# A change to a kernel

A Trainium2 kernel in Tile. Each change is traced through the code before it is run; then its result is given, and at the end why.

## The inputs

From the reference program:

~~~python
D_MODEL = 1024
BATCH = 1
SEQ = 512
DEPTH = 1
MEM_LEN = 256
HG_HEADS = 4
HG_KEY_DIM = 128
HG_VAL_DIM = 128
HG_KW = HG_HEADS * HG_KEY_DIM
HG_VW = HG_HEADS * HG_VAL_DIM
HG_CHUNK = 64
ATT_Q_HEADS = 8
ATT_KV_HEADS = 2
ATT_GROUP = ATT_Q_HEADS // ATT_KV_HEADS
ATT_HEAD_DIM = 64
ATT_QW = ATT_Q_HEADS * ATT_HEAD_DIM
ATT_KVW = ATT_KV_HEADS * ATT_HEAD_DIM
WINDOW = 128
ATT_BLOCK = 128
ROPE_THETA = 500000.0
ROT_DIM = ATT_HEAD_DIM // 4
MEM_HEADS = 4
MEM_HEAD_DIM = D_MODEL // MEM_HEADS
D_FF = 2816
CONV_WIDTH = 3
NORM_EPS = 1e-6
IN_SPLITS = (HG_KW, HG_KW, HG_KW, HG_VW, HG_VW, ATT_QW, ATT_KVW, ATT_KVW, D_MODEL, D_MODEL)
IN_COLS = sum(IN_SPLITS)
SPLIT_IDX = [int(c) for c in np.cumsum(IN_SPLITS)[:-1]]
DEPTH_2 = 2
N_EVEN = (DEPTH_2 + 1) // 2
N_ODD = DEPTH_2 // 2
POOL_WINDOWS = (2, 4, 8, 16)
POOL_GROUPS = len(POOL_WINDOWS)
POOL_DIM = D_MODEL // 2
POOL_GROUP_DIM = POOL_DIM // POOL_GROUPS
MLA_HEADS = 8
QK_NOPE_DIM = D_MODEL // 16
Q_BLOCK = 128
def setup_inputs(seed=0):
    out = dict(first_inputs(seed))
    for name, value in second_inputs(seed + 1).items():
        if name != "x":
            out[name + "_2"] = value
    return out
def setup_inputs(seed=0):
    import zlib
    import numpy as np
    out = dict(_drawn_inputs(seed))
    spreads = {}
    factors = {'norm_mix': 3.517,
     'hg_norm': 5.359,
     'attn_sink': 64.0,
     'norm_mem': 8.0,
     'norm_mem_kv': 8.0,
     'norm_ffn': 2.682,
     'conv_b': 7.71,
     'a_q_a_norm_2': 8.0,
     'a_kv_a_norm_2': 5.766,
     'a_q_head_norm_2': 8.0,
     'a_k_head_norm_2': 8.0,
     'ffn2_norm_2': 7.688,
     'a_pool_scale_2': 7.448}
    for name, (base, spread) in spreads.items():
        noise = np.random.default_rng([zlib.crc32(name.encode()), seed]).standard_normal(out[name].shape)
        drawn = base * np.exp(spread * noise) if base else spread * noise
        out[name] = __import__('jax').numpy.asarray(drawn.astype(out[name].dtype))
    for name, factor in factors.items():
        out[name] = (out[name] * factor).astype(out[name].dtype)
    return out
~~~

## The kernel

This version passes the check below. Parts that the changes do not touch are left out, as marked.

~~~python
from contextlib import ExitStack
import numpy as np
import concourse.bass as bass
import concourse.tile as tile
from concourse import mybir
from concourse._compat import with_exitstack
F32 = mybir.dt.float32
F32R = mybir.dt.float32r
U8 = mybir.dt.uint8
I32 = mybir.dt.int32
AF = mybir.ActivationFunctionType
ALU = mybir.AluOpType
AX = mybir.AxisListType
S = 512
D = 1024
M = 256
NF = 22
HF = NF // 2
EPS = 1e-6
BIG = 3.0e38
TINY = 2.0 ** -60
LEVELS = (32, 16, 8, 4, 2, 1)
PCOLS = {}
# ... lines 24 to 33 left out
NPAR = _n
CCOLS = {}
# ... lines 36 to 39 left out
NCST = _n
NMSK = 32 * 5
def ts(i, n=128):
    return slice(i * n, (i + 1) * n)
@with_exitstack
def two_blocks(ctx: ExitStack, tc: tile.TileContext, a: dict, out: bass.AP, upto=99):
    nc = tc.nc
    one = ctx.enter_context(tc.tile_pool(name="one", bufs=1))
    wp = ctx.enter_context(tc.tile_pool(name="wp", bufs=3))
    tp = ctx.enter_context(tc.tile_pool(name="tp", bufs=3))
    phase = [one]
    def slot(tag, shape=(128, 512), dt=F32, pool=None):
        return (pool or one).tile(list(shape), dt, tag=tag, name=tag)
    def mslot(i):
        return phase[0].tile([128, 520], F32, tag=f"s{i}", name=f"s{i}")
    def tmp(n=512, dt=F32):
        return tp.tile([128, 520], dt, tag="tmp", name="tmp")[:, :n]
    def ctmp(n=512):
        return phase[0].tile([128, 512], F32, tag="ctmp", name="ctmp", bufs=3)[:, :n]
    pcount = [0]
    banks = [None, 0]
    def set_banks(**bufs):
        if banks[0] is not None:
            banks[0].__exit__(None, None, None)
        banks[0] = tc.tile_pool(name="pp", bufs=1, space=bass.MemoryType.PSUM, reuse_waits="tile")
        banks[1] = banks[0].__enter__()
        banks.append(bufs)
    ctx.callback(lambda: banks[0].__exit__(None, None, None))
    def bank(tag):
        bufs = banks[-1]
        tag = tag if tag in bufs else "pc" if "pc" in bufs else "pg"
        return banks[1].tile([128, 512], F32, tag=tag, name=tag, bufs=bufs[tag])
    def psum():
        return bank("pg")
    def cpsum():
        return bank("pc")
    def npsum():
        return bank("pn")
    def opsum():
        return bank("po")
    par = one.tile([128, NPAR], F32, name="par")
    cst = one.tile([128, NCST], F32, name="cst")
    msk = one.tile([128, NMSK], U8, name="msk")
    nc.sync.dma_start(par, a["par"])
    x = [one.tile([128, 512], F32, name=f"x{c}") for c in range(8)]
    def P(name, i, n=1):
        o = PCOLS[name] + i
        return par[:, o:o + n]
    def C(name, n, i=0):
        o = CCOLS[name] + i
        return cst[:, o:o + n]
# ... lines 91 to 93 left out
    def weights(src, n, view=None):
        extra[1] += 1
        if extra[0] is not None and extra[1] % 5 >= 3:
            pool, sfx, bufs = extra[0], "x", 2
        else:
            pool, sfx, bufs = wp, "", 3
        wr = pool.tile([128, 1024], F32, tag="wr" + sfx, name="wr", bufs=bufs + (sfx == ""))
        wh = pool.tile([128, 1024], F32R, tag="wh" + sfx, name="wh", bufs=bufs)
        wl = pool.tile([128, 1024], F32R, tag="wl" + sfx, name="wl", bufs=bufs)
        nc.sync.dma_start(wr[:, :n] if view is None else view(wr[:, :n]), src)
        nc.scalar.copy(wh[:, :n], wr[:, :n])
        nc.vector.tensor_tensor(wl[:, :n], wr[:, :n], wh[:, :n].bitcast(F32), ALU.subtract)
        return wh, wl
    def mm3(ps, lh, ll, rh, rl, first, last):
        nc.tensor.matmul(ps, lh, rh, start=first, stop=False)
        nc.tensor.matmul(ps, lh, rl, start=False, stop=False)
        nc.tensor.matmul(ps, ll, rh, start=False, stop=last)
    def split(src, ht, lt):
        nc.scalar.copy(ht, src)
        nc.vector.tensor_tensor(lt, src, ht.bitcast(F32), ALU.subtract)
    def split_g(src, g, ht, lt):
        nc.scalar.activation(ht, src, AF.Copy, scale=g)
        nc.vector.scalar_tensor_tensor(lt, src, g, ht.bitcast(F32), ALU.mult, ALU.subtract)
    def unit(w, n, kc, cols=128):
        return weights(w[n], kc * cols, lambda t: t.rearrange("p (k m) -> p k m", k=kc))
    def project(w, n, kc, ah, al, ps=None, cols=128, w0=None):
        wh, wl = unit(w, n, kc, cols) if w0 is None else w0
        ps = psum() if ps is None else ps
        for k in range(kc):
            mm3(ps, wh[:, ts(k, cols)], wl[:, ts(k, cols)], ah[k], al[k], k == 0, k == kc - 1)
        return ps
    def project2(w, n, kc, ah, al):
        wh, wl = weights(w[n:n + 2].rearrange("n p k m -> p n k m"), 2 * kc * 128,
                         lambda t: t.rearrange("p (n k m) -> p n k m", n=2, k=kc))
        res = []
        for j in range(2):
            ps = psum()
            for k in range(kc):
                o = ts(j * kc + k)
                mm3(ps, wh[:, o], wl[:, o], ah[k], al[k], k == 0, k == kc - 1)
            res.append(ps)
        return res
    class Acc:
        def __init__(self, tag):
            self.t = (phase[0] if tag == "acc2" else one).tile([128, 512], F32, tag=tag, name=tag, bufs=1)
            self.n = 0
        def add(self, src, scale=1.0, last=False, n=512, eng=None):
            if self.n == 0:
                nc.scalar.activation(self.t[:, :n], src, AF.Square, scale=scale)
            else:
                q = tmp(n)
                nc.scalar.activation(q, src, AF.Square, scale=scale)
                (nc.vector if last else eng or nc.gpsimd).tensor_tensor(self.t[:, :n], self.t[:, :n], q, ALU.add)
            self.n += 1
    def keep(n=4):
        keep.i = (keep.i + 1) % 8
        return one.tile([128, 8], F32, tag=f"kp{keep.i}", name="kp")[:, :n]
    keep.i = 0
    def small(n=8):
        return tp.tile([128, 16], F32, tag="sm", name="sm", bufs=12)[:, :n]
    mhalf = one.tile([128, 8], F32, name="mhalf")
    nc.vector.memset(mhalf, -0.5)
    def colsum(src, nt=4, rows=128, ps=None, o=0):
        r = rows if isinstance(rows, slice) else slice(0, rows)
        ps = npsum() if ps is None else ps
        for i in range(nt):
            nc.tensor.matmul(ps[:, o + i:o + i + 1], src[r, ts(i)], ones[r, 0:1], start=True, stop=True)
        return ps
    def rsqrt(ms, n):
        r = keep(n)
        nc.gpsimd.tensor_tensor(r, ms, mhalf[:, :n], ALU.pow)
        return r
    def rstd(src, width, nt=4, rows=128):
        ps = colsum(src, nt, rows)
        ms = small(nt)
        nc.vector.tensor_scalar(ms, ps[:, :nt], 1.0 / width, EPS, ALU.mult, ALU.add)
        return rsqrt(ms, nt)
    def spread_ps(col, nt=4):
        ps = npsum()
        for i in range(nt):
            nc.tensor.matmul(ps[:, ts(i)], col[:, i:i + 1].to_broadcast([128, 128]), ident, start=True, stop=True)
        return ps
    def spread(col, nt=4, tag="rb"):
        ps = spread_ps(col, nt)
        pool, bufs = (one, 2) if tag == "rb" else (phase[0], 1)
        rb = pool.tile([128, 512], F32, tag=tag, name=tag, bufs=bufs)[:, :nt * 128]
        nc.scalar.copy(rb, ps[:, :nt * 128])
        return rb
    xh = [None] * 8
    xl = [None] * 8
    def xtiles(c):
        xh[c] = slot(f"xh{c}", dt=F32R)
        xl[c] = slot(f"xl{c}", dt=F32R)
    class Prep:
        def __init__(self, gain, i0=0):
            self.gain, self.i0 = gain, i0
            self.acc = Acc("acc")
        def operand(self, c):
            xtiles(c)
            split_g(x[c], P(self.gain, self.i0 + c), xh[c], xl[c])
        def __call__(self, c):
            self.operand(c)
            self.acc.add(x[c], last=c == 7)
        def finish_col(self):
            self.col = rstd(self.acc.t, D)
        def finish_row(self):
            self.rb = spread(self.col)
    def hslot(i):
        return slot(f"hh{i}", dt=F32R), slot(f"hl{i}", dt=F32R)
    def residual(ps, c, rb=None, f=1.0):
        if rb is None:
            nc.vector.tensor_tensor(x[c], x[c], ps, ALU.add)
        else:
            t = tmp()
            nc.vector.scalar_tensor_tensor(t, ps, f, rb, ALU.mult, ALU.mult)
            nc.vector.tensor_tensor(x[c], x[c], t, ALU.add)
    def ffn(prep, gate, up, goff, uoff, wd, factor, nxt, conv=False):
        for half in range(2):
            hh, hl = [], []
            for j in range(HF):
                n = half * HF + j
                pg = project(gate, goff + n, 8, xh, xl)
                if n == 0:
                    prep.finish_col()
                pu = project(up, uoff + n, 8, xh, xl)
                if n == 0:
                    prep.finish_row()
                rb = prep.rb
                if conv:
                    g = tmp(514)
                    nc.gpsimd.memset(g[:, 0:1], 0.0)
                    nc.gpsimd.memset(g[:, 513:514], 0.0)
                    nc.vector.tensor_tensor(g[:, 1:513], pg, rb, ALU.mult)
                    y = ctmp()
                    nc.scalar.activation(y, g[:, 0:512], AF.Identity, scale=P("conv_w", n), bias=P("conv_b", n))
                    for k in (1, 2):
                        nc.vector.scalar_tensor_tensor(
                            y, g[:, k:k + 512], P("conv_w", 22 * k + n), y, ALU.mult, ALU.add)
                else:
                    y = ctmp()
                    nc.vector.tensor_tensor(y, pg, rb, ALU.mult)
                nc.scalar.activation(y, y, AF.Silu)
                nc.vector.tensor_tensor(y, y, pu, ALU.mult)
                h, l = hslot((half * HF + j) % 12)
                split(y, h, l)
                hh.append(h)
                hl.append(l)
            for c in range(8):
                ps = psum()
                for k0, k1 in ((0, 6), (6, HF)):
# ... lines 244 to 246 left out
                    for k in range(k0, k1):
                        mm3(ps, wh[:, ts(k - k0)], wl[:, ts(k - k0)], hh[k], hl[k], k == 0, k == HF - 1)
                residual(ps, c, prep.rb, factor)
                if half == 1:
                    nxt(c)
    def dump():
        for c in range(8):
            nc.sync.dma_start(out[ts(c)], x[c])
    def steps(gen, n):
        for _ in range(n):
            if next(gen, gen) is gen:
                return
    mixers = tc.tile_pool(name="mix", bufs=1)
    phase[0] = mixers.__enter__()
    set_banks(pg=3, pc=4, po=1)
    QR, FZF, FZB, GR, QA, KA, VA, GTR, GTA = 0, 4, 8, 12, 16, 20, 21, 22, 30
    win = a["w_in"]
# ... lines 264 to 270 left out
    nc.sync.dma_start(cst, a["cst"])
    posi = slot("hh0", dt=I32)
    nc.sync.dma_start(posi, bass.AP(a["positions"].tensor, 0, [[0, 128], [1, 512]]))
    nc.scalar.copy(small(8), mhalf)
    prep = Prep("norm_mix")
    for c in range(8):
        prep.operand(c)
    for c in range(8):
        prep.acc.add(x[c], eng=nc.vector)
    ps_ka = project(win, KA, 8, xh, xl, w0=w_ka)
    prep.finish_col()
    ps_va = project(win, VA, 8, xh, xl, w0=w_va)
    prep.finish_row()
    rb, rcol = prep.rb, prep.col
    cos, sin = slot("hl6"), slot("hl7")
    ang, kq, ta = ctmp(), ctmp(), ctmp()
    nc.vector.tensor_copy(ang, posi)
# ... lines 288 to 300 left out
    lbt = one.tile([128, 32], F32, name="lbt")
# ... lines 302 to 315 left out
    tinyc = one.tile([128, 1], F32, name="tinyc")
    nc.vector.memset(tinyc, TINY)
    nsink = one.tile([128, 8], F32, name="nsink")
    nc.vector.tensor_scalar(nsink, P("attn_sink", 0, 8), -1.0, None, ALU.mult)
    scan = phase[0].tile([128, 520], F32, name="scan")
    nc.gpsimd.memset(scan, 1.0)
    nc.gpsimd.memset(scan.rearrange("p (c i) -> p c i", i=65)[:, :, 0:1], 0.0)
    SWAP = [(i + 8) % 16 if i < 16 else i for i in range(32)]
    def rotated(ps, dst):
        t, u = tmp(), tmp()
        nc.vector.tensor_tensor(t, ps, rb, ALU.mult)
        nc.vector.stream_shuffle(u, t, SWAP)
        nc.gpsimd.tensor_tensor(t, t, cos, ALU.mult)
        nc.vector.tensor_tensor(u, u, sin, ALU.mult)
        nc.vector.tensor_tensor(dst, t, u, ALU.add)
    ka, va = slot("hl4"), slot("hl5")
    rotated(ps_ka, ka)
    vt = tmp()
    nc.vector.tensor_tensor(vt, ps_va, rb, ALU.mult)
    ps = opsum()
    for i in range(4):
        nc.tensor.transpose(ps[:, ts(i)], vt[:, ts(i)], ident)
    nc.scalar.copy(va, ps)
    qa = []
    for c in range(4):
        q = slot(f"hl{c}")
        rotated(project(win, QA + c, 8, xh, xl), q)
        qa.append(q)
    mskf = ctmp(NMSK)
    nc.sync.dma_start(mskf, a["msk"])
    nc.vector.tensor_copy(msk, mskf)
    def gla_proj(h):
        b = h % 2
        q = mslot(b)[:, :512]
        t, u = tmp(), tmp()
        nc.vector.tensor_tensor(t, project(win, QR + h, 8, xh, xl), rb, ALU.mult)
        nc.scalar.activation(u, t, AF.Tanh, scale=0.5)
        nc.vector.scalar_tensor_tensor(q, u, 1.0, t, ALU.add, ALU.mult)
        nc.vector.tensor_scalar(q, q, float(0.5 * 128 ** -0.5), None, ALU.mult)
        res = [q]
        yield
        for d, z in ((0, FZF), (1, FZB)):
            t = tmp()
            nc.vector.tensor_tensor(t, project(win, z + h, 8, xh, xl), rb, ALU.mult)
            nc.scalar.activation(t, t, AF.Tanh, scale=0.5)
            i = 4 * d + h
            nc.vector.tensor_scalar(t, t, fa[:, i:i + 1], fb[:, i:i + 1], ALU.mult, ALU.add)
            k = mslot(2 + 2 * d + b)[:, :512]
            nc.vector.tensor_scalar(k, t, -1.0, 1.0, ALU.mult, ALU.add)
            cc = mslot(6 + 2 * d + b)
            cv = cc.rearrange("p (c i) -> p c i", i=65)
            nc.gpsimd.memset(cv[:, :, 0:1], 0.0)
            nc.scalar.activation(cv[:, :, 1:65], t.rearrange("p (c i) -> p c i", i=64), AF.Ln, bias=tinyc)
            nc.vector.tensor_tensor_scan(cc, scan, cc, 0.0, ALU.mult, ALU.add)
            res += [k, cv]
            if d == 1:
                heads[h] = res
            yield
    heads = {}
    def gx():
        return phase[0].tile([128, 512], F32, tag="gx", name="gx", bufs=4)
    def gla_core(h):
        q, kf, cf, kb, cb = heads[h]
        incf, incb = cf[:, :, 1:65], cb[:, :, 0:64]
        s4 = phase[0].tile([128, 2560], F32, tag="big", name="big")
        sd = s4.rearrange("p (a b) -> p a b", b=640)[:, :, 0:128]
        sb = phase[0].tile([128, 128], F32, tag="sb", name="sb", bufs=2)
        sb3 = sb.rearrange("p (a b) -> p a b", b=32)
        def blocks(lt, rt):
            ps = cpsum()
            for i in range(4):
                for j in range(4):
                    o = ts(4 * i + j, 32)
                    nc.tensor.matmul(ps[ts(j, 32), ts(i, 32)], lt[:, o], rt[:, o], start=True, stop=True)
            return ps[:, 0:128]
        ks = ctmp()
        nc.gpsimd.tensor_tensor(ks, kf, kb, ALU.add)
        nc.scalar.copy(sb, blocks(q, ks))
        yield
        for li, m in enumerate(LEVELS):
            nb = 32 // m
            sh = [128, 8, nb, m]
            ka_, qa_ = gx(), gx()
            half = lambda t, s: t.rearrange("p (c b t j) -> p c b t j", c=8, t=2, j=m)[:, :, :, s, :]
            flat = lambda t, s: t.rearrange("p (b t j) -> p b t j", t=2, j=m)[:, :, s, :]
            inner = lambda t, s: t.rearrange("p c (b t j) -> p c b t j", t=2, j=m)[:, :, :, s, :]
            bdf, bdb = [c[:, :, 0:64].rearrange("p c (b j) -> p c b j", j=2 * m)[:, :, :, m:m + 1].to_broadcast(sh)
                        for c in (cf, cb)]
            nc.gpsimd.tensor_tensor(half(ka_, 0), bdf, inner(incf, 0), ALU.subtract)
            nc.gpsimd.tensor_tensor(half(qa_, 1), inner(incf, 1), bdf, ALU.subtract)
            nc.gpsimd.tensor_tensor(half(ka_, 1), inner(incb, 1), bdb, ALU.subtract)
            nc.gpsimd.tensor_tensor(half(qa_, 0), bdb, inner(incb, 0), ALU.subtract)
            nc.scalar.activation(ka_, ka_, AF.Exp)
            nc.scalar.activation(qa_, qa_, AF.Exp)
            nc.vector.tensor_tensor(flat(ka_, 0), flat(ka_, 0), flat(kf, 0), ALU.mult)
            nc.vector.tensor_tensor(flat(ka_, 1), flat(ka_, 1), flat(kb, 1), ALU.mult)
            nc.vector.tensor_tensor(qa_, qa_, q, ALU.mult)
            if m == 32:
                ps = cpsum()
                for i in range(4):
                    for g in range(4):
                        r, cl = ts(4 * i + g, 32), ts(4 * i + (g ^ 1), 32)
                        nc.tensor.matmul(ps[ts(g, 32), ts(i, 32)], ka_[:, r], qa_[:, cl], start=True, stop=True)
                for g in range(4):
                    nc.scalar.copy(sd[ts(g, 32), :, ts(g ^ 1, 32)],
                                   ps[ts(g, 32), 0:128].rearrange("p (a b) -> p a b", b=32))
            else:
# ... lines 423 to 428 left out
        for d, k, cv, inc in ((0, kf, cf, incf), (1, kb, cb, incb)):
            ex = phase[0].tile([128, 16], F32, tag="ex", name="ex", bufs=2)
# ... lines 431 to 440 left out
            nc.scalar.activation(ex, ex, AF.Exp)
            ea, eb = gx(), gx()
            nc.scalar.activation(v3(ea), inc, AF.Exp)
            nc.gpsimd.tensor_tensor(v3(eb), cv[:, :, 64:65].to_broadcast([128, 8, 64]), inc, ALU.subtract)
# ... lines 445 to 451 left out
        ps = cpsum()
        for i in range(4):
            for d in range(2):
                kc, qc = side[d]
                r, cl = (0, 64) if d == 0 else (64, 0)
                nc.tensor.matmul(ps[r:r + 64, ts(i, 64)], kc[:, i * 128 + r:i * 128 + r + 64],
                                 qc[:, i * 128 + cl:i * 128 + cl + 64], start=True, stop=True)
        for r, cl in ((0, 64), (64, 0)):
            nc.scalar.copy(sd[r:r + 64, :, cl:cl + 64], ps[r:r + 64, 0:256].rearrange("p (a b) -> p a b", b=64))
        yield
        for w, eo in ((128, 0), (256, 8)):
# ... lines 463 to 468 left out
            for d in range(2):
# ... lines 470 to 478 left out
                if w == 128:
                    for bb in range(2):
                        ko, qo = (2 * bb, 2 * bb + 1) if d == 0 else (2 * bb + 1, 2 * bb)
                        nc.tensor.matmul(pss[0][:, ts(2 * bb + d)], xx[:, ts(ko)], xx[:, ts(qo)],
                                         start=True, stop=True)
                else:
                    ps = cpsum()
                    ko, qo = (0, 1) if d == 0 else (1, 0)
                    for r in range(2):
                        nc.tensor.matmul(ps[:, ts(r, 256)], xx[:, ts(2 * ko + r)], xx[:, ts(qo, 256)],
                                         start=True, stop=True)
                    o = 2 * ko * 512 + qo * 256
                    nc.scalar.copy(bass.AP(s4.tensor, s4.offset + o, [s4.ap[0], [512, 2], [1, 256]]),
                                   ps.rearrange("p (a b) -> p a b", b=256))
            if w == 128:
                nc.scalar.copy(bass.AP(s4.tensor, s4.offset + 128, [s4.ap[0], [1280, 2], [384, 2], [1, 128]]),
                               pss[0].rearrange("p (a d b) -> p a d b", a=2, d=2))
            yield
        for j in range(4):
            nc.scalar.copy(sd[ts(j, 32), :, ts(j, 32)], sb[ts(j, 32)].rearrange("p (a b) -> p a b", b=32))
        po = cpsum()
        for i in range(4):
            nc.tensor.matmul(po, vr[i][:, ts(h)], s4[:, ts(i, 512)], start=i == 0, stop=i == 3)
        sq = ctmp()
        nc.scalar.activation(sq, po, AF.Square)
        nc.vector.scalar_tensor_tensor(gs[h], po, P("hg_norm", h), gs[h], ALU.mult, ALU.mult)
        rc = rstd(sq, 128)
        yield
# ... lines 507 to 509 left out
    def softmax_tail(p, offs, den, extra=None):
        rd = small(4)
        if extra is not None:
            nc.vector.tensor_tensor(den, den, extra, ALU.add)
        nc.vector.reciprocal(rd, den)
        for i in range(4):
            o0, o1 = offs[i], offs[i + 1]
            nc.vector.tensor_scalar(p[:, o0:o1], p[:, o0:o1], rd[:, i:i + 1], None, ALU.mult)
    def ptile():
        return phase[0].tile([128, 1280], F32, tag="p", name="p", bufs=2)
    def hcols(n=4):
        return [phase[0].tile([128, 4], F32, tag="hc", name="hc", bufs=8) for _ in range(n)]
    woffs = (0, 256, 640, 1024, 1280)
    def window():
        for c in range(4):
            pts = []
            for half in range(2):
                hd = c + 4 * half
# ... lines 528 to 530 left out
                for i in range(4):
                    lo, hi = max(0, i - 1), min(4, i + 2)
                    n = (hi - lo) * 128
                    sc = cpsum()
                    nc.tensor.matmul(sc[:, :n], qa[c][rows, ts(i)], ka[rows, lo * 128:hi * 128],
                                     start=True, stop=True)
                    if i in (1, 2):
                        sv = sc[:, :512].rearrange("p (a b) -> p a b", b=256)[:, :, 0:128]
                        mv = C("wm", 256).rearrange("p (a b) -> p a b", b=128)
                    else:
                        sv = sc[:, 128:256] if i == 0 else sc[:, 0:128]
                        mv = C("wm", 128, 128) if i == 0 else C("wm", 128)
                    nc.vector.tensor_tensor(sv, sv, mv, ALU.min)
                    nc.vector.tensor_reduce(mx[:, i:i + 1], sc[:, :n], AX.X, ALU.max)
                    nc.vector.tensor_scalar(nm[:, i:i + 1], mx[:, i:i + 1], -0.125, nsink[:, hd:hd + 1],
                                            ALU.mult, ALU.min)
                    nc.scalar.activation(p[:, woffs[i]:woffs[i] + n], sc[:, :n], AF.Exp, bias=nm[:, i:i + 1],
                                         scale=0.125, accum_out=den[:, i:i + 1])
                    yield
                nc.scalar.activation(es, nm, AF.Exp, bias=P("attn_sink", hd))
                softmax_tail(p, woffs, den, es)
                pts.append(p)
            po = opsum()
            for i in range(4):
                lo, hi = max(0, i - 1), min(4, i + 2)
                n = (hi - lo) * 128
                pbs = []
                for p in pts:
                    pt = cpsum()
                    for j in range(hi - lo):
                        nc.tensor.transpose(pt[:, ts(j)], p[:, woffs[i] + j * 128:woffs[i] + j * 128 + 128], ident)
                    pb = ctmp()
                    nc.scalar.copy(pb[:, :n], pt[:, :n])
                    pbs.append(pb)
                yield
                for j in range(hi - lo):
                    for half in range(2):
                        o = (lo + j) * 128 + 64 * half
                        nc.tensor.matmul(po[ts(half, 64), ts(i)], va[:, o:o + 64], pbs[half][:, ts(j)],
                                         start=j == 0, stop=j == hi - lo - 1)
            t = slot(f"hh{8 + c}")
            nc.scalar.copy(t, po)
            oa.append(t)
            yield
    oa, sgr, sga, gs = [], [], [], []
    def gate(c, base, dst, tag):
        t = slot(tag)
        nc.vector.tensor_tensor(t, project(win, base + c, 8, xh, xl), rb, ALU.mult)
        nc.scalar.activation(t, t, AF.Tanh, scale=0.5)
        dst.append(t)
    def swish2(c):
        t, u = slot(f"hl{8 + c}"), tmp()
        nc.vector.tensor_tensor(t, project(win, GR + c, 8, xh, xl), rb, ALU.mult)
        nc.scalar.activation(u, t, AF.Tanh, scale=0.5)
        nc.vector.scalar_tensor_tensor(t, u, 1.0, t, ALU.add, ALU.mult)
        gs.append(t)
    wgen = window()
    vps = [psum(), psum(), psum(), opsum()]
    for k2 in range(4):
        wh, wl = weights(a["w_in_v"][0][:, 2 * k2:2 * k2 + 2], 1024, lambda t: t.rearrange("p (k m) -> p k m", m=512))
        for kk in range(2):
            k = 2 * k2 + kk
            for i in range(4):
                nc.tensor.matmul(vps[i], xh[k][:, ts(i)], wh[:, ts(kk, 512)], start=k == 0, stop=False)
                nc.tensor.matmul(vps[i], xl[k][:, ts(i)], wh[:, ts(kk, 512)], start=False, stop=False)
                nc.tensor.matmul(vps[i], xh[k][:, ts(i)], wl[:, ts(kk, 512)], start=False, stop=k == 7)
    vr = []
    for i in range(4):
        v = mslot(10 + i)[:, :512]
        nc.scalar.activation(v, vps[i], AF.Copy, scale=rcol[:, i:i + 1])
        vr.append(v)
    pg = gla_proj(0)
# ... lines 603 to 605 left out
    def fillers():
        for h in range(4):
# ... lines 608 to 614 left out
            if h < 2:
                for c in range(4):
                    gate(4 * h + c, GTR, sgr, f"hh{4 * h + c}")
                    yield
        for c in range(8):
            gate(c, GTA, sga, f"hl{c}")
            yield
    def cores():
        for h in range(4):
            yield from gla_core(h)
# ... lines 625 to 634 left out
    for c, t in enumerate(oa):
        h, l = slot(f"xh{c}", dt=F32R), slot(f"xl{c}", dt=F32R)
        split(t, h, l)
        yh.append(h)
        yl.append(l)
    for c in range(0, 8, 2):
        for j, ps in enumerate(project2(a["w_br_att"], c, 4, yh[:4], yl[:4])):
            nc.vector.scalar_tensor_tensor(sga[c + j], sga[c + j], 1.0, ps, ALU.add, ALU.mult)
    for c, t in enumerate(gs):
        h, l = slot(f"xh{4 + c}", dt=F32R), slot(f"xl{4 + c}", dt=F32R)
        split(t, h, l)
        yh.append(h)
        yl.append(l)
    kmh, kml = [], []
    macc = Acc("acc2")
    for c2 in range(4):
        t = mslot(c2)[:, :512]
        nc.sync.dma_start(t.rearrange("p (k m) -> p k m", k=2),
                          a["mem"][c2 * 256:(c2 + 1) * 256].rearrange("(k p) m -> p k m", p=128))
        h, l = hslot(8 + c2)
        for j in range(2):
            c = 2 * c2 + j
            o = ts(j, 256)
            split_g(t[:, o], P("norm_mem_kv", c), h[:, o], l[:, o])
            macc.add(t[:, o], n=256, last=c == 7)
            kmh.append(h[:, o])
            kml.append(l[:, o])
    mh, ml = [], []
    for c in range(0, 8, 2):
        for j, ps in enumerate(project2(a["w_br_rec"], c, 4, yh[4:], yl[4:])):
            t = sgr[c + j]
            nc.vector.scalar_tensor_tensor(t, t, 1.0, ps, ALU.add, ALU.mult)
            nc.gpsimd.tensor_tensor(t, t, sga[c + j], ALU.add)
            u = tmp()
            nc.scalar.activation(u, t, AF.Copy, scale=0.5)
            h, l = hslot(c + j)
            split(u, h, l)
            mh.append(h)
            ml.append(l)
    prep = Prep("norm_mem")
    for c in range(8):
        if c == 0:
            kcol = rstd(macc.t, D, nt=2)
        if c == 2:
            krb = spread(kcol, nt=2, tag="rb2")
        residual(project(a["w_mix_out"], c, 8, mh, ml), c)
        prep(c)
    if upto == 1:
        dump()
        mixers.__exit__(None, None, None)
        return
    km = []
    for c in range(8):
        if c % 2 == 0:
            kt = mslot(4 + c // 2)[:, :512]
        ps = psum()
        project(a["w_mem_k"], c, 8, kmh, kml, ps=ps[:, :256])
        nc.vector.tensor_tensor(kt[:, ts(c % 2, 256)], ps[:, :256], krb, ALU.mult)
        km.append(kt[:, ts(c % 2, 256)])
    vm = [[None, None], [None, None]]
    def mem_values(nn):
        vps = [psum() for _ in range(2)]
        for k2 in range(4):
            wh, wl = weights(a["w_mem_v"][nn][:, 2 * k2:2 * k2 + 2], 1024,
                             lambda t: t.rearrange("p (k m) -> p k m", m=512))
            for kk in range(2):
                k = 2 * k2 + kk
                for i in range(2):
                    nc.tensor.matmul(vps[i], kmh[k][:, ts(i)], wh[:, ts(kk, 512)], start=k == 0, stop=False)
                    nc.tensor.matmul(vps[i], kml[k][:, ts(i)], wh[:, ts(kk, 512)], start=False, stop=False)
                    nc.tensor.matmul(vps[i], kmh[k][:, ts(i)], wl[:, ts(kk, 512)], start=False, stop=k == 7)
            if k2 < 3:
                yield
        for i in range(2):
            v = mslot(8 + 2 * nn + i)[:, :512]
            nc.scalar.activation(v, vps[i], AF.Copy, scale=kcol[:, i:i + 1])
            vm[nn][i] = v
        yield
    moffs = (0, 256, 512, 768, 1024)
    oh, ol, qm = [], [], []
    def mem_q(c):
        q = mslot(c % 4)[:, :512]
        nc.vector.tensor_tensor(q, project(a["w_mem_q"], c, 8, xh, xl), prep.rb, ALU.mult)
        qm.append(q)
    def mem_head(hd):
        p = ptile()
        nm, den = hcols(2)
        for i in range(4):
            sc = cpsum()
            for j in range(2):
                nc.tensor.matmul(sc[:, :256], qm[2 * hd + j][:, ts(i)], km[2 * hd + j], start=j == 0, stop=j == 1)
            nc.vector.tensor_reduce(nm[:, i:i + 1], sc[:, :256], AX.X, ALU.max)
            nc.vector.tensor_scalar(nm[:, i:i + 1], nm[:, i:i + 1], -0.0625, None, ALU.mult)
            nc.scalar.activation(p[:, ts(i, 256)], sc[:, :256], AF.Exp, bias=nm[:, i:i + 1], scale=0.0625,
                                 accum_out=den[:, i:i + 1])
            if i % 2:
                yield
        softmax_tail(p, moffs, den)
        yield
        pts = []
        for mt in range(2):
            pt = cpsum()
            for i in range(4):
                nc.tensor.transpose(pt[:, ts(i)], p[:, i * 256 + mt * 128:i * 256 + mt * 128 + 128], ident)
            pb = gx()
            nc.scalar.copy(pb, pt)
            pts.append(pb)
            yield
        for j in range(2):
            col = hd * 256 + j * 128
            po = cpsum()
            for mt in range(2):
                nc.tensor.matmul(po, vm[col // 512][mt][:, col % 512:col % 512 + 128], pts[mt],
                                 start=mt == 0, stop=mt == 1)
            h, l = hslot(2 * hd + j)
            split(po, h, l)
            oh.append(h)
            ol.append(l)
            yield
    prep.finish_col()
    steps(mem_values(0), 99)
    prep.finish_row()
    mem_q(0)
    mem_q(1)
    def fillers():
        for c in range(2, 5):
            mem_q(c)
            yield
        g = mem_values(1)
        for _ in range(2):
            steps(g, 2)
            yield
        for c in range(5, 8):
            mem_q(c)
            yield
    fill = fillers()
    for hd in range(4):
        g = mem_head(hd)
        while True:
            if next(g, g) is g:
                break
            if next(g, g) is g:
                break
            steps(fill, 1)
    prep = Prep("norm_ffn")
    for c in range(8):
        residual(project(a["w_mem_o"], c, 8, oh, ol), c)
        prep(c)
    if upto == 2:
        dump()
    mixers.__exit__(None, None, None)
    if upto == 2:
        return
    class Prep2(Prep):
        def __init__(self):
            self.acc = Acc("acc")
            self.acc2 = Acc("acc2")
            self.gg = one.tile([128, 8], F32, name="gg")
            nc.vector.tensor_tensor(self.gg, P("final_norm", 0, 8), P("ffn1_norm_2", 0, 8), ALU.mult)
        def __call__(self, c):
            xtiles(c)
            split_g(x[c], self.gg[:, c:c + 1], xh[c], xl[c])
            self.acc.add(x[c], last=c == 7)
            self.acc2.add(x[c], scale=P("final_norm", c), last=c == 7)
        def finish_col(self):
            self.r1 = r1 = rstd(self.acc.t, D)
            ps = colsum(self.acc2.t)
            ms = small(4)
            nc.vector.tensor_tensor(ms, r1, r1, ALU.mult)
            nc.vector.tensor_tensor(ms, ms, ps[:, :4], ALU.mult)
            nc.vector.tensor_scalar(ms, ms, 1.0 / D, EPS, ALU.mult, ALU.add)
            self.col = keep(4)
            nc.vector.tensor_tensor(self.col, r1, rsqrt(ms, 4), ALU.mult)
        def finish_row(self):
            self.rb = spread(self.col)
            rb1 = spread(self.r1, tag="rb2")
            for c in range(8):
                nc.vector.scalar_tensor_tensor(x[c], x[c], P("final_norm", c), rb1, ALU.mult, ALU.mult)
    def network():
        pool = tc.tile_pool(name="net", bufs=1, reuse_waits="tile")
        phase[0] = extra[0] = pool.__enter__()
        set_banks(pg=7, pn=1)
        return pool
    def network_end(pool):
        pool.__exit__(None, None, None)
        extra[0] = None
# ... lines 821 to 823 left out
    prep = nxt
# ... lines 825 to 831 left out
    prep = nxt
# ... lines 833 to 837 left out
    mixers = tc.tile_pool(name="mix2", bufs=1, reuse_waits="tile")
    phase[0] = mixers.__enter__()
    set_banks(pg=2, pc=4, pn=1, po=1)
    zw = a["a_w_in_2"]
    tq, tk, tk2 = mslot(0)[:, :512], mslot(1)[:, :512], mslot(2)[:, :512]
    nc.sync.dma_start(tq, a["rot_q"])
    nc.sync.dma_start(tk[64:128], a["rot_k"][:, 0:512])
    nc.sync.dma_start(tk2[64:128], a["rot_k"][:, 512:1024])
    def latent(n0, nch, gname, tags, accname):
        hs, ls = [], []
        acc = Acc(accname)
        for c in range(nch):
            ps = project(zw, n0 + c, 8, xh, xl)
            h = slot(tags[2 * c], dt=F32R, pool=None if tags[2 * c][0] == "h" else phase[0])
            l = slot(tags[2 * c + 1], dt=F32R, pool=None if tags[2 * c][0] == "h" else phase[0])
            split_g(ps, P(gname, c), h, l)
            acc.add(ps, last=True)
            hs.append(h)
            ls.append(l)
        return hs, ls, acc
    def lat_col(acc, width):
        ps = colsum(acc.t)
        ms = small(4)
        nc.vector.tensor_tensor(ms, r1sq, ps[:, :4], ALU.mult)
        nc.vector.tensor_scalar(ms, ms, 1.0 / width, EPS, ALU.mult, ALU.add)
        c = keep(4)
        nc.vector.tensor_tensor(c, r1, rsqrt(ms, 4), ALU.mult)
        return c
    kvh, kvl, kvacc = latent(7, 2, "a_kv_a_norm_2", ("hh8", "hl8", "hh9", "hl9"), "acc2")
    prep.finish_col()
    r1 = prep.col
    r1sq = keep(4)
    nc.vector.tensor_tensor(r1sq, r1, r1, ALU.mult)
    qh_, ql_, qacc = latent(4, 3, "a_q_a_norm_2", ("hh10", "hl10", "hh11", "hl11", "lh", "ll"), "hh7")
    prep.finish_row()
    kvcol = lat_col(kvacc, 256)
    kps = project(a["a_w_rope_2"], 0, 8, xh, xl)
    kvb = spread(kvcol, tag="rb2")
    kr0, ksq, kr = mslot(3)[:, :512], mslot(4)[:, :512], mslot(5)[:, :512]
    up = slice(64, 128)
    nc.vector.tensor_tensor(kr0[up], kps[up], prep.rb[up], ALU.mult)
    nc.scalar.activation(ksq[up], kr0[up], AF.Square)
    nc.vector.tensor_scalar(kr0[up], kr0[up], P("kh", 0)[up], None, ALU.mult)
    nc.vector.stream_shuffle(kr[up], kr0[up], [(i + 16) % 32 for i in range(32)])
    nc.vector.tensor_tensor(kr0[up], kr0[up], tk[up], ALU.mult)
# ... lines 883 to 889 left out
    wh, wl = weights(a["a_w_kv_v_2"][0], 1024, lambda t: t.rearrange("p (k m) -> p k m", m=512))
    vv = []
    for i in range(4):
        ps = psum()
        for k in range(2):
            mm3(ps, kvh[k][:, ts(i)], kvl[k][:, ts(i)], wh[:, ts(k, 512)], wl[:, ts(k, 512)], k == 0, k == 1)
        v = mslot(6 + i)[:, :512]
        nc.scalar.activation(v, ps, AF.Copy, scale=kvcol[:, i:i + 1])
        vv.append(v)
    pool_in = {}
    def pooled(g):
        w = 2 << g
        ps = project(zw, g, 8, xh, xl)
        u = mslot(10)
        nc.gpsimd.memset(u[:, 0:8], 0.0)
        nc.vector.tensor_tensor(u[:, 8:520], ps, prep.rb, ALU.mult)
        s0 = u
        step = 1
        while step < w:
            s1 = tmp(520)
            if step < 8:
                nc.gpsimd.memset(s1[:, 0:8], 0.0)
# ... lines 912 to 919 left out
        h, l = hslot(g % 2)
        split(u[:, 8:520], h, l)
        pool_in[g] = (h, l)
    coffs = (0, 128, 384, 768, 1280)
    qt, kt, qs, sqs = {}, {}, {}, {}
    def q_proj(hd):
        ps = psum()
        project(a["a_w_q_up_2"], hd, 3, qh_, ql_, ps=ps)
        sq = gx()
        nc.scalar.activation(sq[0:96], ps[0:96], AF.Square)
        t = mslot((1, 2, 3)[hd % 3])[:, :512]
        nc.vector.scalar_tensor_tensor(t, ps, P("qh", 0), tq, ALU.mult, ALU.mult)
        qt[hd], sqs[hd] = t, [sq]
    def k_proj(pr):
        ps = project(a["a_w_kv_k_2"], pr, 2, kvh, kvl)
        for half in range(2):
            hd = 2 * pr + half
            t = mslot((11, 12, 13, 14)[hd % 4])[:, :512]
            nc.vector.tensor_tensor(t[0:64], ps[ts(half, 64)], kvb[ts(half, 64)], ALU.mult)
            sq = gx()
            nc.scalar.activation(sq[0:64], t[0:64], AF.Square)
            kt[hd] = t
            sqs[hd, 1] = sq
    def norm_col(hd):
        pc = colsum(sqs[hd][0], rows=96)
        colsum(sqs[hd, 1], rows=64, ps=pc, o=4)
        ms = small(8)
        nc.vector.tensor_tensor(ms[:, 0:4], qcol2, pc[:, 0:4], ALU.mult)
        nc.vector.tensor_tensor(ms[:, 4:8], pc[:, 4:8], krs, ALU.add)
        nc.vector.tensor_scalar(ms, ms, 1.0 / 96, EPS, ALU.mult, ALU.add)
        rr = phase[0].tile([128, 8], F32, tag="rr", name="rr", bufs=4)
        nc.gpsimd.tensor_tensor(rr, ms, mhalf[:, :8], ALU.pow)
        qs[hd] = rr
    def norm_row(hd):
        rr = qs[hd]
        c = phase[0].tile([128, 4], F32, tag="qs", name="qs", bufs=4)
        nc.vector.tensor_tensor(c, rr[:, 0:4], qcol, ALU.mult)
        nc.vector.tensor_scalar(c, c, float(96 ** -0.5), None, ALU.mult)
        qs[hd] = c
        pk = spread_ps(rr[:, 4:8])
        t = kt[hd]
        nc.vector.scalar_tensor_tensor(t[0:64], t[0:64], P("kh", 0)[0:64], pk[0:64], ALU.mult, ALU.mult)
        nc.vector.tensor_tensor(t[up], kr[up], pk[up], ALU.mult)
    ath, atl = [None] * 8, [None] * 8
    soft = {}
    def score(hd, i):
        if hd not in soft:
            soft[hd] = (phase[0].tile([128, 1280], F32, tag="p", name="p", bufs=3), *hcols(2))
        p, nm, den = soft[hd]
        n = (i + 1) * 128
        sc = cpsum()
        nc.tensor.matmul(sc[:, :n], qt[hd][:, ts(i)], kt[hd][:, :n], start=True, stop=True)
        nc.vector.tensor_tensor(sc[:, ts(i)], sc[:, ts(i)], C("wm", 128, 128), ALU.min)
        nc.vector.tensor_reduce(nm[:, i:i + 1], sc[:, :n], AX.X, ALU.max)
        nc.vector.tensor_scalar(nm[:, i:i + 1], nm[:, i:i + 1], qs[hd][:, i:i + 1], -1.0, ALU.mult, ALU.mult)
        nc.scalar.activation(p[:, coffs[i]:coffs[i] + n], sc[:, :n], AF.Exp, bias=nm[:, i:i + 1],
                             scale=qs[hd][:, i:i + 1], accum_out=den[:, i:i + 1])
    pos = {}
    def value(pr, j):
        if j == 0:
            pos[pr] = opsum()
        po, pbs = pos[pr], []
        for half in range(2):
            p = soft[2 * pr + half][0]
            pt = cpsum()
            for i in range(j, 4):
                nc.tensor.transpose(pt[:, ts(i)], p[:, coffs[i] + j * 128:coffs[i] + j * 128 + 128], ident)
            pb = ctmp()
            nc.scalar.copy(pb[:, j * 128:], pt[:, j * 128:])
            pbs.append(pb)
        for half in range(2):
            nc.tensor.matmul(po[ts(half, 64), j * 128:], vv[j][:, ts(2 * pr + half, 64)], pbs[half][:, j * 128:],
                             start=j == 0, stop=j == 3)
        if j == 3:
            c = 4 + pr
            ath[c], atl[c] = hslot(c)
            split(po, ath[c], atl[c])
    def pool_out(g):
        wph, wpl = weights(a["a_w_pool_2"][:, g], 128)
        ps = psum()
        mm3(ps, wph[:, :128], wpl[:, :128], *pool_in[g], True, True)
        ath[g], atl[g] = hslot(g)
        split_g(ps, P("a_pool_scale_2", g), ath[g], atl[g])
    k_proj(0)
    q_proj(0)
# ... lines 1005 to 1046 left out
    for c in range(8):
        residual(project(a["a_w_out_2"], c, 8, ath, atl), c)
        nxt(c)
    prep = nxt
# ... lines 1051 to 1058 left out
    prep = nxt
    nxt = Prep("mix_norm_2", 8)
    ffn(prep, a["ffn1_w_gate_2"], a["ffn1_w_up_2"], NF, NF, a["ffn1_w_down_2"][1], 0.5, nxt)
    prep = nxt
    cw = a["c_w_in_2"]
    ch, cl = [], []
    for c in range(8):
        pc = project(cw, 8 + c, 8, xh, xl)
        if c == 0:
            prep.finish_col()
        ph = project(cw, 16 + c, 8, xh, xl)
        if c == 0:
            prep.finish_row()
        rb = prep.rb
# ... lines 1073 to 1082 left out
        pb = project(cw, c, 8, xh, xl)
# ... lines 1084 to 1092 left out
    prep = nxt
    def last(c):
        nc.sync.dma_start(out[ts(c)], x[c])
    ffn(prep, a["ffn2_w_gate_2"], a["ffn2_w_up_2"], NF, NF, a["ffn2_w_down_2"][1], 0.5, last)
    network_end(net)
def _fm(w):
    k, n = w.shape
    return np.ascontiguousarray(w.reshape(k // 128, 128, n // 128, 128).transpose(2, 1, 0, 3))
def _mv(w):
    k, n = w.shape
    return np.ascontiguousarray(w.reshape(k // 128, 128, n // 512, 512).transpose(2, 1, 0, 3))
# ... lines 1104 to 1106 left out
    def put(name, v):
        v = np.asarray(v, f)
        cst[:, CCOLS[name]:CCOLS[name] + v.shape[1]] = v
# ... lines 1110 to 1139 left out
    def put(name, v):
        v = v.reshape(-1, 128).T
        par[:, PCOLS[name]:PCOLS[name] + v.shape[1]] = v
# ... lines 1143 to 1184 left out
def kernel(**inputs):
    import concourse.bacc as bacc
    from concourse.bass_utils import run_bass_kernel_spmd
    arrays = _layout(inputs)
    nc = bacc.Bacc("TRN2", target_bir_lowering=False, num_devices=1, dynamic_dma_scratch_size=1024)
    aps = {k: nc.dram_tensor(f"in_{k}", v.shape, mybir.dt.from_np(v.dtype), kind="ExternalInput").ap()
           for k, v in arrays.items()}
    out = nc.dram_tensor("out_x", (D, S), F32, kind="ExternalOutput").ap()
    with tile.TileContext(nc) as tc:
        two_blocks(tc, aps, out)
    res = run_bass_kernel_spmd(nc, [{f"in_{k}": v for k, v in arrays.items()}], core_ids=[0])
    return np.ascontiguousarray(res.results[0]["out_x"].T)[None]
~~~

## The check

Each version is built for the chip and then run in the instruction-level simulator with its race detector on. The run must end, and the outputs must be finite and agree with the reference within bounds. A version can fail by a data race, a semaphore race, a deadlock, NaN or inf, wrong values, a read of memory that it has not written, or a refusal by the build. The simulator fills memory that was never written with NaN and refuses most reads of bytes that still belong to an earlier tile. Tile gives a tile its slot at its first write; tiles of one tag take their slots in the order in which the code first writes them, while other ready work may be reordered; a deadlock over slots is found when the kernel is built.

## Change 1, to the kernel above

~~~diff
--- before.py
+++ after.py
@@ -372,8 +372,8 @@
                 heads[h] = res
             yield
     heads = {}
-    def gx():
-        return phase[0].tile([128, 512], F32, tag="gx", name="gx", bufs=4)
+    def gx(dt=F32):
+        return phase[0].tile([128, 512], dt, tag="gx", name="gx", bufs=4)
     def gla_core(h):
         q, kf, cf, kb, cb = heads[h]
         incf, incb = cf[:, :, 1:65], cb[:, :, 0:64]
@@ -683,15 +683,20 @@
         dump()
         mixers.__exit__(None, None, None)
         return
+    def rslot(i):
+        return phase[0].tile([128, 520], F32R, tag=f"s{i}", name=f"s{i}")[:, :512]
     km = []
     for c in range(8):
         if c % 2 == 0:
-            kt = mslot(4 + c // 2)[:, :512]
+            kh, kl = rslot(4 + c // 2), slot(f"hl{c}", dt=F32R)
         ps = psum()
         project(a["w_mem_k"], c, 8, kmh, kml, ps=ps[:, :256])
-        nc.vector.tensor_tensor(kt[:, ts(c % 2, 256)], ps[:, :256], krb, ALU.mult)
-        km.append(kt[:, ts(c % 2, 256)])
+        t, o = tmp(256), ts(c % 2, 256)
+        nc.vector.tensor_tensor(t, ps[:, :256], krb, ALU.mult)
+        split(t, kh[:, o], kl[:, o])
+        km.append((kh[:, o], kl[:, o]))
     vm = [[None, None], [None, None]]
+    vml = phase[0].tile([128, 2560], F32R, tag="big", name="big")
     def mem_values(nn):
         vps = [psum() for _ in range(2)]
         for k2 in range(4):
@@ -706,23 +711,25 @@
             if k2 < 3:
                 yield
         for i in range(2):
-            v = mslot(8 + 2 * nn + i)[:, :512]
-            nc.scalar.activation(v, vps[i], AF.Copy, scale=kcol[:, i:i + 1])
-            vm[nn][i] = v
+            vh, vl = rslot(8 + 2 * nn + i), vml[:, ts(2 * nn + i, 512)]
+            split_g(vps[i], kcol[:, i:i + 1], vh, vl)
+            vm[nn][i] = (vh, vl)
         yield
     moffs = (0, 256, 512, 768, 1024)
     oh, ol, qm = [], [], []
     def mem_q(c):
-        q = mslot(c % 4)[:, :512]
-        nc.vector.tensor_tensor(q, project(a["w_mem_q"], c, 8, xh, xl), prep.rb, ALU.mult)
-        qm.append(q)
+        t, h, l = tmp(), rslot(c % 4), slot(f"hh{c}", dt=F32R)
+        nc.vector.tensor_tensor(t, project(a["w_mem_q"], c, 8, xh, xl), prep.rb, ALU.mult)
+        split(t, h, l)
+        qm.append((h, l))
     def mem_head(hd):
         p = ptile()
         nm, den = hcols(2)
         for i in range(4):
             sc = cpsum()
             for j in range(2):
-                nc.tensor.matmul(sc[:, :256], qm[2 * hd + j][:, ts(i)], km[2 * hd + j], start=j == 0, stop=j == 1)
+                h, l = qm[2 * hd + j]
+                mm3(sc[:, :256], h[:, ts(i)], l[:, ts(i)], *km[2 * hd + j], j == 0, j == 1)
             nc.vector.tensor_reduce(nm[:, i:i + 1], sc[:, :256], AX.X, ALU.max)
             nc.vector.tensor_scalar(nm[:, i:i + 1], nm[:, i:i + 1], -0.0625, None, ALU.mult)
             nc.scalar.activation(p[:, ts(i, 256)], sc[:, :256], AF.Exp, bias=nm[:, i:i + 1], scale=0.0625,
@@ -736,16 +743,15 @@
             pt = cpsum()
             for i in range(4):
                 nc.tensor.transpose(pt[:, ts(i)], p[:, i * 256 + mt * 128:i * 256 + mt * 128 + 128], ident)
-            pb = gx()
-            nc.scalar.copy(pb, pt)
+            pb = gx(F32R), gx(F32R)
+            split(pt, *pb)
             pts.append(pb)
             yield
         for j in range(2):
             col = hd * 256 + j * 128
             po = cpsum()
             for mt in range(2):
-                nc.tensor.matmul(po, vm[col // 512][mt][:, col % 512:col % 512 + 128], pts[mt],
-                                 start=mt == 0, stop=mt == 1)
+                mm3(po, *[v[:, ts(col % 512 // 128)] for v in vm[col // 512][mt]], *pts[mt], mt == 0, mt == 1)
             h, l = hslot(2 * hd + j)
             split(po, h, l)
             oh.append(h)
~~~

### Trace

1. Hunks in order.
 - `gx(dt)`: tag `gx`, bufs=4, dtype now selectable.
 - `rslot(i)`: F32R view of tag `s{i}`, [128,520] cut to 512.
 - `km`: high part in `rslot(4 + c // 2)`, low part in `hl{c}` (c even), staged through `tmp(256)`.
 - `vml`: tag `big`, [128,2560] F32R. Value highs go in s8..s11, lows in 512-column pieces of `vml`.
 - `mem_q`: `tmp`, high in s{c%4}, low in `hh{c}`.
 - `mem_head`: scores by `mm3` into `sc[:, :256]`; two `gx(F32R)` per `mt`; PV by `mm3` into `po`.

2. Do the new tags need space? `gx` stays [128,512] at 4 bytes, `s{i}` stays [128,520], and `big` stays [128,2560] in the same `mix` pool. `hh{c}` and `hl{c}` have the shape `hslot` gives them in `one`. No tag is larger and no new one appears, so SBUF is unchanged. PSUM tags stay pg=3, pc=4, po=1, which is 8 banks.

3. `km` loop. c=0: kh=s4, kl=hl0, `o`=0:256. c=1 keeps both tiles, `o`=256:512. c=2: s5, hl2. c=6: s7, hl6; c=7 takes its second half. What did hl0..hl6 hold? The lows `ml` from `hslot(c + j)`, last read by `project(a["w_mix_out"], c, 8, mh, ml)`, all eight of which precede this loop. The new tile of each bufs=1 tag waits for those reads. `kmh/kml` are in hh8..hh11 and hl8..hl11, which are not touched.

4. Operands there: `t` is [128,256], read from `ps[:, :256]` times `krb`, which has nt*128 = 256 columns. `split(t, kh[:, o], kl[:, o])` has ScalarE write the high part and VectorE subtract it, all [128,256] in SBUF. Both halves of kh and kl are filled before any score reads them.

5. Could a low part be overwritten by the outputs? `hslot(2 * hd + j)` writes hh0..hh7 and hl0..hl7, the same tags as the q and k lows.
 - Head 0 writes hh0, hl0, hh1, hl1. The q lows there are qm[0], qm[1], and hl0 holds the lows of km[0], km[1]. All are read only by head 0's scores, which are issued earlier.
 - Head 1 writes hh2, hl2, hh3, hl3: lows of qm[2], qm[3] and km[2], km[3], head 1's own.
 - Head 3 writes hh6, hl6, hh7, hl7: the same pattern.
 Every output therefore displaces only operands its own head has finished with. PE work needed for the release stands earlier in the code, so no slot cycle forms.

6. Does each `mem_q` come in time? `mem_head` yields 2 (scores) + 1 + 2 + 2 = 7 times. The driver takes two and then one filler: three fillers per head, and the seventh yield is followed by the end. Head 0 runs mem_q(2), (3), (4); head 1 runs two pieces of mem_values(1) and mem_q(5); head 2 runs mem_q(6), (7). Head 1 needs qm[2], qm[3]: present. Head 2 needs qm[4], qm[5]: present. Head 3 needs qm[6], qm[7]: present. Tags s0..s3 recycle as follows: mem_q(4) takes s0 after head 0's scores, mem_q(5) takes s1 in head 1, and mem_q(6), (7) take s2, s3 after head 1's scores. In each `hh{c}`, mem_q(c) first-writes before the output of head c//2.

7. `vml`. The former owner of `big` is `s4` of `gla_core`, last printed read by `nc.tensor.matmul(po, vr[i][:, ts(h)], s4[:, ts(i, 512)]...)`, whose results had to feed `gs` and the whole mix before this. The first write of `vml` is in mem_values(0): columns 0:512 and 512:1024. mem_values(1) writes 1024:1536 and 1536:2048. Heads 0 and 1 have col//512 = 0 and read only the first two; heads 2 and 3 read the last two. Is vm[1] complete by then? The generator yields after k2=0,1,2 and at its end, so two `steps(g, 2)` finish it in head 1. Columns 2048:2560 are never read.

8. `split_g(vps[i], kcol[:, i:i + 1], vh, vl)`: ScalarE reads the PSUM bank, then VectorE reads the same bank and `ht`. The Trainium skill's PSUM page says two engines on one bank and quadrant collide, even for reads. Here VectorE needs `ht`, which ScalarE finishes writing first, so the two reads are ordered. VectorE has only one PSUM tensor input, `src`. `kcol` is a `keep` tile; after it only `prep.finish_col()` takes another of the eight, so it survives until mem_values(1). The same data edge orders the two reads in `split(pt, *pb)`.

9. Is `gx` with 4 buffers enough? One head makes (g0,g1) at mt=0 and (g2,g3) at mt=1, exactly four, all live until PV. Both PV passes (j=0,1) follow without another `gx`. The next head's first pair waits for those matmuls. On PSUM, head 0's `po` tiles are requested before the next head's `sc` and `pt`, so pc=4 cannot be filled by waiting later tiles.

10. Accumulation. Scores: j=0 has start on its first matmul and j=1 stops on its last; six matmuls go to one 256-column region. A fresh `sc` is taken per i, so no other group is open in that bank. PV: `po` is 512 fp32, one bank; mt=0 starts, mt=1 stops. `first_mm` clears bits once per group.

11. Argument order: `mm3(ps, lh, ll, rh, rl, ...)` receives h, l, then `*km` = (kh, kl). PV receives the list (vh, vl) sliced by `ts(col % 512 // 128)`: hd=0 gives 0,1; hd=1 gives 2,3; hd=2 (col=512, 640) gives 0,1. This equals the old `col % 512:col % 512 + 128`. `pts[mt]` is (high, low). Stationary operands are 128 columns, moving ones 256 or 512, all F32R on both sides.

12. Values: the product keeps hi·hi + hi·lo + lo·hi and drops lo·lo, the form every projection producing q, k and v already uses. The omitted term is second order in the rounding, small beside typical fp32 noise even with sharp scores. Whether the bound is tight cannot be read here.

13. Other scratch: `tmp(256)` and mem_q's `tmp()` have bufs=3, each read only by its own split. In pg=3, mem_values holds two banks and no mem_q runs between its steps. The reused names `t`, `o`, `kh`, `kl` are not free variables of any printed closure.

14. Weighing: no fault was found. The riskiest new access is the reuse of hh/hl for q and k lows beside `hslot(2 * hd + j)`; it closes because km's lows sit in `hl{c}` with c = 2·hd, read only by head hd's own scores. The remaining doubt is accuracy. The forecast is that the version should pass.

Verdict before the run: it passes the check (chance of passing: 90 in 100).

### Result

The version passed the check.

## Why change 1 passed

A near version deadlocked:

~~~text
DeadlockException: Deadlock detected!
Tile hl8_4271 (needed by I-4306, InstTensorTensor from kernel.py::113) is waiting for a slot of tag 'hl8' (without tag= or offset=, a tile's tag is its name) of pool 'one' (bufs=1); all of that tag's slots are held by hl8_3704.
Tile hl9_4343 (needed by I-4378, InstTensorTensor from kernel.py::113) is waiting for a slot of tag 'hl9' (without tag= or offset=, a tile's tag is its name) of pool 'one' (bufs=1); all of that tag's slots are held by hl9_3716.
[cut]
~~~

From that version to this one:

~~~diff
--- before.py
+++ after.py
@@ -689,5 +689,5 @@
     for c in range(8):
         if c % 2 == 0:
-            kh, kl = rslot(4 + c // 2), slot(f"hl{8 + c // 2}", dt=F32R)
+            kh, kl = rslot(4 + c // 2), slot(f"hl{c}", dt=F32R)
         ps = psum()
         project(a["w_mem_k"], c, 8, kmh, kml, ps=ps[:, :256])
@@ -719,5 +719,5 @@
     oh, ol, qm = [], [], []
     def mem_q(c):
-        t, h, l = tmp(), rslot(c % 4), slot(f"hh{8 + c % 4}", dt=F32R)
+        t, h, l = tmp(), rslot(c % 4), slot(f"hh{c}", dt=F32R)
         nc.vector.tensor_tensor(t, project(a["w_mem_q"], c, 8, xh, xl), prep.rb, ALU.mult)
         split(t, h, l)
~~~

The place where this could break is the lifetime of `kmh` and `kml`. `hslot(8 + c2)` puts them in hh8 to hh11 and hl8 to hl11, and they stay live through the last `nc.tensor.matmul(vps[i], kmh[k]...)` of `mem_values(1)`, which runs as a filler during head 1.

The near version put the key lows in `slot(f"hl{8 + c // 2}", dt=F32R)`. The message shows hl8_4271, needed by the subtract I-4306 in `split`, waiting for hl8_3704, and hl9_4343 likewise for hl9_3716. The holders are the `kml` tiles, still to be read by the remaining key projections and both value passes. Likely closing edges: the subtracts for c=0, 1 and 2 keep all three `tmp` slots, so c=3 cannot evacuate its bank; the three `pg` banks fill and the value matmuls never start. The printed message is cut before any such tile.

In code order too, head 0's scores need the key lows while `mem_values(1)` is written after head 0. The old `slot(f"hh{8 + c % 4}", dt=F32R)` clashed with `kmh` in the same way; the printed part does not show it.

Here `slot(f"hl{c}", dt=F32R)` and `slot(f"hh{c}", dt=F32R)` take tags whose `ml` and `mh` were last read by the `w_mix_out` projections, all earlier. The rule, one slot per bufs=1 tag until its last reader, comes from code and message.

The trace in hindsight. The forecast was right. Step 3 decided it: it placed `kmh/kml` in hh8 to hh11 and hl8 to hl11 and found the new lows outside them, with the old `ml` read for the last time by the eight `w_mix_out` projections. Steps 5 and 6 close the other end: head hd's outputs displace only that head's own q and k lows, and the recount of seven yields and three fillers per head holds. 

Step 3 did not say that `kmh/kml` live until `mem_values(1)`. Step 12 left the accuracy bound open; the pass settles it for the check's inputs. Step 7 rested partly on `gla_core` lines left out. The pass says nothing about a chip.

To carry over. When a change adds low-part tiles on borrowed bufs=1 tags, list the current owner of each tag and its last reader, including readers inside generators run later as fillers. Check that this reader neither needs the new tile nor waits behind work that does.
